# A change to a kernel

A Trainium2 kernel in raw Bass. Each change is traced through the code before it is run; then its result is given, and at the end why.

## The inputs

From the reference program:

~~~python
D_MODEL = 1024
BATCH = 1
SEQ = 512
DEPTH = 2
CHUNK = 64
HGRN_BLOCK = 16
SB_BLOCK = 128
N_EVEN = (DEPTH + 1) // 2
N_ODD = DEPTH // 2
A_HEADS = 4
A_DK = 128
A_DV = 128
A_QK = A_HEADS * A_DK
A_V = A_HEADS * A_DV
B_HEADS = 4
B_HD = 128
B_WIDTH = B_HEADS * B_HD
P_EVEN = 2 * A_QK + 2 * A_V + 3 * B_WIDTH
MIX_EVEN = A_V + B_WIDTH
C_HEADS = 8
C_DQK = 64
C_DV = 128
C_QK = C_HEADS * C_DQK
C_V = C_HEADS * C_DV
C_CONV = 4
P_ODD = 2 * C_QK + 2 * C_V + 2 * C_HEADS
FFN_DIM = 2816
FFN_CONV = 3
EPS = 1e-6
DEPTH_2 = 1
HEAD_DIM = 64
N_HEADS = D_MODEL // HEAD_DIM
N_HEADS_A = N_HEADS // 2
N_HEADS_B = N_HEADS - N_HEADS_A
DILATED_CONFIGS = ((128, 1), (512, 4), (2048, 16))
BLOCK = 128
KV_RANK = D_MODEL // 8
IDX_HEADS = 8
IDX_DIM = 64
IDX_SCALE = (IDX_HEADS * IDX_DIM) ** -0.5
TOPK_MAX = 256
D_FF = -(-8 * D_MODEL // (3 * 256)) * 256
D_IN = sum(SPLITS)
_drawn_inputs = setup_inputs
def setup_inputs(seed=0):
    out = dict(first_inputs(seed))
    for name, value in second_inputs(seed + 1).items():
        if name != "x":
            out[name + "_2"] = value
    return out
def setup_inputs(seed=0):
    import zlib
    import numpy as np
    out = dict(_drawn_inputs(seed))
    spreads = {}
    factors = {'norm_mix_g': 4.187,
     'norm_ffn_g': 4.337,
     'hgrn_norm_g': 7.382,
     'odd_conv_b': 7.48,
     'odd_norm_g': 8.0,
     'ffn_conv_b': 5.152,
     'b_ada_2': 3.361,
     'g_attn_2': 3.771,
     'kv_norm_g_2': 8.0,
     'g_ffn_2': 8.0,
     'g_final_2': 2.791}
    for name, (base, spread) in spreads.items():
        noise = np.random.default_rng([zlib.crc32(name.encode()), seed]).standard_normal(out[name].shape)
        drawn = base * np.exp(spread * noise) if base else spread * noise
        out[name] = jnp.asarray(drawn.astype(out[name].dtype))
    for name, factor in factors.items():
        out[name] = (out[name] * factor).astype(out[name].dtype)
    return out
~~~

## The kernel

This version passes the check below. Parts that the changes do not touch are left out, as marked.

~~~python
from contextlib import ExitStack
import numpy as np
import concourse.bass as bass
from concourse import mybir
F32 = mybir.dt.float32
F32R = mybir.dt.float32r
U8 = mybir.dt.uint8
ALU = mybir.AluOpType
ACT = mybir.ActivationFunctionType
ds = bass.ds
P = 128
D = 1024
T = 512
KT = D // P
NTB = T // P
FF = 2816
FT = FF // P
EPS = 1e-6
CHUNK = 1024
RAW = 2
SPL = 4
TRI = sum(T - P * i for i in range(NTB))
NEG = -1e30
TAKEN = -3e38
TOPK = min(256, T // 4)
# ... lines 26 to 29 left out
COL = {}
NCOL = 0
for _name, _n in COLS:
    COL[_name] = NCOL
    NCOL += _n
# ... lines 35 to 41 stand in the diff
_g = (1, 1, 1, 1)
for _name, _n, _u in PHASES:
    N0[_name], G0[_name] = NCHUNK, _g
    NCHUNK += _n
    _g = tuple(a + b for a, b in zip(_g, _u))
ADA_EARLY = 16
ADA_SLOTS = 4
WARM = (2, 4, 4, 8)
DOWN = (8, 8, 6)
OFF_I = [0, 512, 1024, 896]
OFF_J = [896, 1024, 512, 0]
BANK_I = [(0, 0), (1, 0), (2, 0), (1, 384)]
BANK_J = [(1, 384), (2, 0), (1, 0), (0, 0)]
def slopes():
# ... lines 56 to 66 stand in the diff
NCONST = 0
for _name, _n in CONST:
    CST[_name] = NCONST
    NCONST += _n
NMASK = 11
def constants():
    p = np.arange(128)[:, None]
    f = np.arange(128)[None, :]
    c = np.zeros((128, NCONST), np.float32)
    c[:, CST["ident"]:][:, :128] = (p == f)
    c[:, CST["ones"]:][:, :128] = 1.0
    c[:, CST["neg_incl"]:][:, :128] = -(p >= f).astype(np.float32)
# ... lines 79 to 81 left out
    u = np.arange(512)[None, :]
    dist = p + 384 - u
    c[:, CST["dist"]:][:, :512] = dist
    mult = (dist >= 0) * ((dist <= 128).astype(int) + (dist % 4 == 0) + (dist % 16 == 0))
    c[:, CST["logmult"]:][:, :512] = np.where(mult > 0, np.log(np.maximum(mult, 1)), NEG)
# ... lines 87 to 99 left out
class Link:
# ... lines 101 to 106 left out
    def inside(self, i, per):
        self.base = self.n
        self.n = self.base + i * per
    def left(self, count, per):
        self.n = self.base + count * per
def build(nc, x_in, wstream, adastream, c_in, cols_in, const_in, mask_in, gatew_in, wiw_in, wuk_in, wuv_in, out):
    with ExitStack() as ctx:
        def sem(name):
            return ctx.enter_context(nc.semaphore(name))
        def sb(name, shape, dt=F32, where=ctx):
            return where.enter_context(nc.sbuf_tensor(name, shape, dt))
# ... lines 118 to 121 left out
        ada_raw = sb("ada_raw", [P, ADA_SLOTS, CHUNK])
        cols = sb("cols", [P, NCOL])
        cact = sb("c_act", [P, 2, D])
# ... lines 125 to 133 left out
        rms = sb("rms", [P, 32])
        rst = sb("rstd", [P, 32])
        work = sb("work", [P, 4, T])
        G = [ctx.enter_context(nc.psum_tensor(f"gemm{i}", [P, T], F32)) for i in range(4)]
        M = [ctx.enter_context(nc.psum_tensor(f"mix{i}", [P, T], F32)) for i in range(4)]
        normps = M[2]
        rstdps = M[3]
        def const(name, n=128, rows=P):
            return cst[0:rows, CST[name]:CST[name] + n]
        def col(name, i=0, n=1):
            return cols[:, ds(COL[name] + i, n)]
        with ExitStack() as r:
            Hhi = sb("h_hi", [P, KT, T], F32R, r)
            Hlo = sb("h_lo", [P, KT, T], F32R, r)
# ... lines 148 to 164 left out
        with ExitStack() as r:
            sb("o_over_h", [P, 2 * KT * T], F32, r)
            NUM = ada_raw[:].rearrange("p s (a t) -> p (s a) t", t=T)
            OE = sb("o_e", [P, 2, TRI], F32, r)
            OW = sb("o_w", [P, 2, TRI], F32, r)
# ... lines 170 to 185 left out
                GF = sb("o_gf", [8, T], F32, gates)
            with ExitStack() as gates:
                GMR = sb("o_gm_hilo", [PAIR, T], F32R, gates)
                GIR = sb("o_gi_hilo", [PAIR, T], F32R, gates)
        with ExitStack() as r:
# ... lines 191 to 215 stand in the diff
        mask_loaded = sem("mask_loaded")
        c_loaded = [sem(f"c_loaded{m}") for m in range(2)]
        small_loaded = sem("small_loaded")
        raw_loaded = [sem(f"raw_loaded{i}") for i in range(RAW)]
        ada_first = [sem(f"ada_first{i}") for i in range(KT)]
# ... lines 221 to 226 left out
        pe_done = sem("pe_done")
        gfree = [sem(f"gemm_free{i}") for i in range(4)]
# ... lines 229 to 237 left out
        hhi_ready = sem("h_hi_tiles")
        h_ready = sem("h_tiles")
# ... lines 240 to 247 left out
        def sig(name):
            if name not in S:
                S[name] = sem(name)
            return S[name]
# ... lines 252 to 257 left out
        def _(sp):
            for m in range(2):
                sp.dma_start(X[:, 2 * m:2 * m + 2, :], x_in[:, 2 * m:2 * m + 2, :]).then_inc(x_loaded[m], 16)
            def ada(a, slot):
                sp.wait_ge(ada_used, a - ADA_SLOTS + 1)
                sp.dma_start(ada_raw[:, slot, :], adastream[ds(a, 1)].rearrange("a p n -> p (a n)")).then_inc(ada_loaded[slot], 16)
            def weights(n, slot, wait):
                if wait:
                    sp.wait_ge(w_split, n - RAW + 1)
                sp.dma_start(raw[:, slot, :], wstream[ds(n, 1)].rearrange("a p n -> p (a n)")).then_inc(raw_loaded[slot], 16)
# ... lines 268 to 287 left out
            sp.wait_ge(h_ready, KT * 5)
            ahead(34, 45, 25)
            first = 4 * 45 + 2 * RAW
# ... lines 291 to 320 left out
        def _(pe):
# ... lines 322 to 325 left out
            def tile_chunk(n, s, bank, uses):
                pe.wait_ge(w_split, n + 1)
                pe.wait_ge(gfree[bank], uses)
                for k in range(KT):
                    mm = three(G[bank][:], whi[s][:, k * P:(k + 1) * P], wlo[s][:, k * P:(k + 1) * P],
                               Hhi[:, k, :], Hlo[:, k, :], k == 0, k == KT - 1)
                mm.then_inc(pe_done, 1)
            def token_body(n, s0, uses, between=None):
                for u in range(4):
                    if u and between is not None:
                        between(u)
                    s = (s0 + u) % SPL
                    pe.wait_ge(w_split, n + u + 1)
                    for j in range(NTB):
                        if u == 0:
                            pe.wait_ge(gfree[j], uses[j])
                        for kk in range(2):
                            k = 2 * u + kk
                            a, b = Hhi[:, k, j * P:(j + 1) * P], Hlo[:, k, j * P:(j + 1) * P]
                            wh, wl = whi[s][:, kk * T:(kk + 1) * T], wlo[s][:, kk * T:(kk + 1) * T]
                            pe.matmul(G[j][:], a, wh, start=(k == 0), stop=False)
                            pe.matmul(G[j][:], a, wl, start=False, stop=False)
                            mm = pe.matmul(G[j][:], b, wh, start=False, stop=(k == KT - 1))
                    mm.then_inc(pe_done, 1)
# ... lines 350 to 364 left out
            def tiles(phase, bodies, done=0, wide=2):
                if done == 0 and phase in FILL:
                    first_tiles(phase, FILL[phase], wide)
                    for u in range(wide, 4):
                        tile_chunk(N0[phase] + u, (N0[phase] + u) % SPL, u, G0[phase][u])
                    first = 1
                else:
                    first = 0
                if bodies > first:
                    with pe.Fori(first, bodies) as i:
                        for u in range(4):
                            tile_chunk(4 * i + N0[phase] + 4 * done + u, (N0[phase] + u) % SPL, u, i + G0[phase][u] + done)
# ... lines 377 to 435 left out
            def stick_z(h):
                bk = G if h % 2 == 0 else M
# ... lines 438 to 448 left out
            def stick_r(h):
                bk = G if h % 2 == 0 else M
# ... lines 451 to 460 left out
            def stick_o(h):
                bk = G if h % 2 == 0 else M
# ... lines 463 to 468 left out
            def level(L):
                bk = M
# ... lines 471 to 560 left out
            def mscores(h):
                rows = slice(64 * (h % 2), 64 * (h % 2) + 64)
# ... lines 563 to 643 left out
            def index_logits(h):
                rows = slice(64 * (h % 2), 64 * (h % 2) + 64)
                bk = M if h % 2 else G
                if h == 0:
                    for u in range(4):
                        pe.wait_ge(gfree[u], G0["attn_in"][u])
# ... lines 650 to 652 left out
                if h >= 2:
                    pe.wait_ge(sig("ix_relu"), h - 1)
                for j in range(NTB):
                    b, o = BANK_J[j]
                    mm = pe.matmul(bk[b][:, o:o + P * (j + 1)], T2[rows, h // 2, j * P:(j + 1) * P], T2[rows, 4, 0:P * (j + 1)],
# ... lines 658 to 661 left out
            for j in range(NTB):
                mm = pe.transpose(M[3][:, 8 * j:8 * j + 8], wirow[:, j * P:(j + 1) * P], const("ident")[0:8, 0:8])
            mm.then_inc(sig("wi_t"), 1)
            for h in range(1, 8):
                index_logits(h)
            pe.wait_ge(sig("ckv_sq"), 1)
            pe.wait_ge(sig("ix_relu"), 8)
# ... lines 669 to 754 stand in the diff
            down("down2", 2)
            norm(6)
        @block.vector
        def _(dve):
            link = Link(dve, dve_step)
            diags = [0]
            def product_sum(w, c, start, total):
                dve.tensor_tensor_reduce(w, w, c, 1.0, start, ALU.mult, ALU.add, total).then_inc(ada_used, 1)
            def ada_chunks(q, turn, us, c):
                if us[0] == 0:
                    dve.wait_ge(mod_added, q - 3)
                for u in us:
                    dve.wait_ge(ada_loaded[u], 16 * turn + 16)
                    product_sum(ada_raw[:, u, :], c, 0.0, modsum[:, u:u + 1])
                if us[-1] == 3:
                    dve.wait_ge(ada_used, 4 * q + 4)
                    dve.tensor_tensor(modv[:, ds(4 * q, 4)], modsum[:], cols[:, ds(4 * q + COL["ada_b"], 4)], ALU.add).then_inc(mod_added, 1)
            C1, C2 = cact[:, 0, :], cact[:, 1, :]
            def residual(n, m, bank, gate):
                dve.wait_ge(pe_done, n + 1)
                dve.scalar_tensor_tensor(out=X[:, ds(m, 1), :].rearrange("p a t -> p (a t)"), in0=G[bank][:], scalar=modv[:, ds(gate + m, 1)],
                                         in1=X[:, ds(m, 1), :].rearrange("p a t -> p (a t)"), op0=ALU.mult, op1=ALU.add).then_inc(gfree[bank], 1)
            def add_square(r, m, slot, first):
# ... lines 778 to 794 left out
            def norm(r, fill, g, shift_scale, first_gain=None):
# ... lines 796 to 816 left out
                def low(k):
                    dve.wait_ge(hhi_ready, KT * fill + k + 1)
                    b = shift_scale[0] + k
                    dve.scalar_tensor_tensor(out=Hlo[:, k, :], in0=work[:, k % 4, :], scalar=modv[:, b:b + 1],
                                             in1=Hhi[:, k, :].bitcast(F32), op0=ALU.add, op1=ALU.subtract).then_inc(h_ready, 1)
# ... lines 822 to 827 left out
            for bank in range(4):
                dve.memset(rms[:, bank:bank + 1], 0.0).then_inc(gfree[bank], 1)
# ... lines 830 to 863 left out
            def stick_p(h):
                bk = G if h % 2 == 0 else M
# ... lines 866 to 876 left out
                    ins = dve.tensor_tensor(PP[:, h % 2, o], PP[:, h % 2, o], const("after"), ALU.mult)
# ... lines 878 to 900 left out
            def copies(L):
                bk = M
# ... lines 903 to 931 left out
                    ins = dve.tensor_scalar(work[:, h, j * P:(j + 1) * P], const("ident"), rst[:, 4 * h + j:4 * h + j + 1], None, ALU.mult)
# ... lines 933 to 1085 left out
            def mweight_sum(h):
# ... lines 1087 to 1091 left out
                dve.tensor_tensor(total[:, 3 * P:T], total[:, 3 * P:T], w[:, OFF_I[3]:OFF_I[3] + P], ALU.add).then_inc(sig("mwsum"), 1)
# ... lines 1093 to 1097 left out
            def variances(turn, heads):
                dve.wait_ge(sig("mabs"), turn)
# ... lines 1100 to 1102 left out
                dve.tensor_tensor(GB[:], GB[:], M[2][0:8, :], ALU.add).then_inc(sig("mvar"), 1)
            def inverses(turn, pair):
                dve.wait_ge(sig("mrms"), turn)
                link(dve.reciprocal(GM[:], GA[:]))
                pair_rows(pair, GM[:]).then_inc(sig("minv"), 1)
            def normed_head(h):
                dve.wait_ge(sig("minv_bc"), h + 1)
                dve.wait_ge(sig("my"), h + 1)
                if h >= 4:
                    dve.wait_ge(h_ready, KT * 4 + h - 3)
                dve.tensor_tensor(work[:, h % 4, :], NUM[:, h, :], M[1 + 2 * (h % 2)][:], ALU.mult).then_inc(sig("mixo"), 1)
# ... lines 1114 to 1144 left out
            normed_x(4, col("final_g", 0, 8), bank=M[1], done=True)
            dve.wait_ge(small_loaded, 112)
            dve.tensor_copy(wi_hi[:], wi_f[:]).then_inc(sig("wi_hi"), 1)
            dve.wait_ge(sig("wi_hi"), 1)
            dve.tensor_tensor(wi_lo[:], wi_f[:], wi_hi[:].bitcast(F32), ALU.subtract).then_inc(sig("wi_split"), 1)
            def seg(j, n=None):
                return slice(OFF_J[j], OFF_J[j] + (P * (j + 1) if n is None else n))
            dve.wait_ge(sig("wi_ready"), 1)
            for h in range(8):
                dve.wait_ge(sig("ix_relu"), h + 1)
                if h >= 1:
                    dve.wait_ge(sig("ix_add"), h)
# ... lines 1157 to 1165 stand in the diff
            rms_n[0] += 1
            inverse_rms(4, rms_n[0])
            spread(0)
            for j in range(NTB):
# ... lines 1170 to 1242 stand in the diff
            norm(6, 8, col("g_ffn", 0, 8), (120, 128))
            ffn("ffn2", 2, None)
            down("down2", 6, 136)
            normed_x(7, col("g_final", 0, 8))
        @block.scalar
        def _(act):
# ... lines 1249 to 1251 left out
            def square(m, slot):
                act.activation(sqt[:, slot, :], X[:, ds(m, 1), :].rearrange("p a t -> p (a t)"), ACT.Square).then_inc(sq_ready, 1)
            def norm(r, fill, shift, table=None):
                nrm[0] += 1
                act.wait_ge(norm_sum, nrm[0])
                act.activation(rms[:, 0:4], normps[:, 0:4], ACT.Sqrt, bias=col("eps"), scale=1.0 / D).then_inc(rms_ready, 1)
# ... lines 1258 to 1260 left out
            def high_tiles(shift):
                for k in range(KT):
                    act.wait_ge(t_ready, scaled[0] + k + 1)
                    act.activation(Hhi[:, k, :], work[:, k % 4, :], ACT.Identity, bias=modv[:, shift + k:shift + k + 1]).then_inc(hhi_ready, 1)
                scaled[0] += KT
            act.dma_start(cact[:, 0, :], c_in[:, 0, :]).then_inc(c_loaded[0], 16)
# ... lines 1267 to 1269 left out
            act.dma_start(cols[:], cols_in).then_inc(cols_loaded, 16)
# ... lines 1271 to 1273 left out
            act.dma_start(cact[:, 1, :], c_in[:, 1, :]).then_inc(c_loaded[1], 16)
            act.wait_ge(c_loaded[0], 16)
            act.activation(cact[:, 0, :], cact[:, 0, :], ACT.Silu).then_inc(cact_ready, 1)
# ... lines 1277 to 1286 left out
            act.activation(rms[:, 0:4], normps[:, 0:4], ACT.Sqrt, bias=col("eps"), scale=1.0 / D).then_inc(rms_ready, 1)
            for k in range(KT):
                act.wait_ge(sig("first_gain"), k + 1)
                act.wait_ge(sig("first_scaled"), k + 1)
                if k >= 4:
                    act.wait_ge(h_ready, k - 3)
                link(act.activation(work[:, k % 4, :], XN[:, k, :], ACT.Identity, scale=acol[:, k:k + 1], bias=modv[:, k:k + 1]))
                act.activation(Hhi[:, k, :], work[:, k % 4, :], ACT.Copy).then_inc(hhi_ready, 1)
            act.wait_ge(c_loaded[1], 16)
            act.activation(cact[:, 1, :], cact[:, 1, :], ACT.Silu).then_inc(cact_ready, 1)
            def empty(c, tile, scale=1.0):
                act.wait_ge(pe_done, N0["even_in"] + c + 1)
                act.activation(PT[:, tile, :], G[c % 4][:], ACT.Copy, scale=scale).then_inc(gfree[c % 4], 1)
            for c in range(8):
                empty(c, 8 + c)
            for u in range(4):
                act.wait_ge(gfree[u], G0["even_in"][u] + 2)
# ... lines 1304 to 1306 left out
            act.activation(rms[:, 30:31], cols[:, 0:1], ACT.Copy).then_inc(sig("lvl_qk"), 1)
            act.activation(KP[:], KK[:], ACT.Copy).then_inc(sig("kp_init"), 1)
# ... lines 1309 to 1312 left out
            for u in range(4):
                act.wait_ge(gfree[u], G0["even_in"][u] + 3)
# ... lines 1315 to 1319 left out
            def stick_soft(h):
                bk = G if h % 2 == 0 else M
# ... lines 1322 to 1330 left out
            def stick_weights(h):
                bk = G if h % 2 == 0 else M
# ... lines 1333 to 1373 left out
            def squares(r, phase, gain=None):
                act.preload_act_table(ACT.Sqrt)
                with act.Fori(0, 2) as i:
                    for u in range(4):
# ... lines 1378 to 1380 left out
                        if gain is not None:
                            act.wait_ge(gsq_added, 4 * i + u + 1)
                            act.activation(work[:, u % 2, :], X[:, ds(4 * i + u, 1), :].rearrange("p a t -> p (a t)"), ACT.Square,
                                           scale=cols[:, ds(4 * i + gain + u, 1)]).then_inc(gsq_ready, 1)
            squares(1, "even_out")
            norm(1, 2, 24, ACT.Gelu_apprx_tanh)
            def ffn(phase, f, taps, bias):
                with act.Fori(0, 11) as i:
                    for jj in range(2):
# ... lines 1390 to 1393 left out
                        if taps is not None:
                            act.activation(y, G[2 * jj][:], ACT.Identity, bias=cols[:, ds(j + bias, 1)],
                                           scale=cols[:, ds(j + taps + 2 * FT, 1)]).then_inc(y_ready, 1)
# ... lines 1397 to 1411 left out
            with act.Fori(0, 2) as i:
                for u in range(4):
# ... lines 1414 to 1416 left out
                    act.activation(y, G[u][:], ACT.Identity, bias=cols[:, ds(c + COL["oconv_b"], 1)],
                                   scale=cols[:, ds(c + COL["oconv_w"] + 24, 1)]).then_inc(sig("oy"), 1)
# ... lines 1419 to 1429 left out
            act.activation(GE[:], GE[:], ACT.Ln, bias=1.0).then_inc(sig("gate_soft"), 1)
            act.wait_ge(sig("gate_m"), 1)
            act.activation(GE[:], GE[:], ACT.Exp, scale=-1.0).then_inc(sig("gate_scans"), 1)
            with act.Fori(0, 2) as i:
                act.wait_ge(pe_done, 4 * i + N0["odd_in"] + 12)
                for j in range(4):
                    act.activation(OV[:, j, ds(512 * i, 512)], G[j][:], ACT.Copy).then_inc(gfree[j], 1)
            def decays(h):
                act.wait_ge(sig("mexpo"), h + 1)
                act.activation(OE[:, h % 2, :], OE[:, h % 2, :], ACT.Exp).then_inc(sig("mexp"), 1)
            def numerators(h):
# ... lines 1441 to 1444 left out
                act.activation(NUM[:, h, :], G[3][:], ACT.Copy).then_inc(sig("mnum"), 1)
            def gate_out(c):
                act.wait_ge(pe_done, N0["odd_in"] + 16 + c + 1)
# ... lines 1448 to 1451 left out
            def roots(turn):
                act.wait_ge(sig("mvar"), turn)
                act.activation(GA[:], GB[:], ACT.Sqrt, scale=1.0 / P).then_inc(sig("mrms"), 1)
            def head_high(h):
                act.wait_ge(sig("mixo"), h + 1)
                act.activation(Hhi[:, h, :], work[:, h % 4, :], ACT.Copy).then_inc(hhi_ready, 1)
# ... lines 1458 to 1477 left out
            act.wait_ge(pe_done, N0["idx_in"])
            act.dma_start(wi_f[:], wiw_in).then_inc(small_loaded, 16)
            act.dma_start(DL[:], const_in[:, CST["dist"]:CST["dist"] + 1024]).then_inc(small_loaded, 16)
            act.dma_start(wuk[:], wuk_in).then_inc(small_loaded, 16)
            act.dma_start(wuv[:], wuv_in).then_inc(small_loaded, 16)
            def root():
                nrm[0] += 1
                act.wait_ge(norm_sum, nrm[0])
                act.activation(rms[:, 0:4], normps[:, 0:4], ACT.Sqrt, bias=col("eps"), scale=1.0 / D).then_inc(rms_ready, 1)
            root()
            act.wait_ge(sig("second_mean"), 1)
            act.activation(rms[:, 8:12], rst[:, 4:8], ACT.Sqrt, bias=col("eps"), scale=1.0 / D).then_inc(rms_ready, 1)
            high_tiles(96)
            for c in range(6):
                act.wait_ge(pe_done, N0["idx_in"] + c + 1)
                if c == 5:
                    link(act.activation(sqt[:, 0, :], G[1][:], ACT.Square))
                act.activation(T2[:, c, :], G[c % 4][:], ACT.Copy).then_inc(gfree[c % 4], 1)
            act.activation(rms[:, 30:31], cols[:, 0:1], ACT.Copy).then_inc(sig("ckv_sq"), 1)
            act.wait_ge(sig("wi_mm"), 1)
            act.activation(wirow, M[0][0:8, :], ACT.Copy, scale=IDX_SCALE).then_inc(sig("wi_rows"), 1)
            act.wait_ge(sig("wi_t"), 1)
            act.activation(wi[:], M[3][:, 0:32], ACT.Copy).then_inc(sig("wi_ready"), 1)
            for h in range(8):
                bk = M if h % 2 else G
# ... lines 1503 to 1568 stand in the diff
            squares(6, "down2")
            root()
    return nc
def tile_chunks(w):
    m = w.shape[1] // 128
    return w.reshape(8, 128, m, 128).transpose(2, 1, 0, 3).reshape(m, 128, 1024)
def token_chunks(w):
    g = w.shape[1] // 512
    return w.reshape(4, 2, 128, g, 512).transpose(3, 0, 2, 1, 4).reshape(4 * g, 128, 1024)
def down_chunks(w):
    t = w.reshape(FT, 128, 8, 128).transpose(2, 1, 0, 3)
    out = np.zeros((8, 3, 128, 8, 128), w.dtype)
    out[:, 0], out[:, 1], out[:, 2, :, :6] = t[:, :, 0:8], t[:, :, 8:16], t[:, :, 16:22]
    return out.reshape(24, 128, 1024)
def pair_tiles(w):
    return w.reshape(D, 2, FT, 128).transpose(0, 2, 1, 3).reshape(D, 2 * FF)
def prepare(i):
    w = i["even_w_in"][0]
    qa, fa, ia, ga, qb, kb, vb = [w[:, 512 * n:512 * n + 512] for n in range(7)]
    o = i["odd_w_in"][0]
    b = i["w_in_2"][0]
    b_qa, b_ka, b_va, b_qb = [b[:, 512 * n:512 * n + 512] for n in range(4)]
    ckv, qi, ki, wi = b[:, 2048:2176], b[:, 2176:2688], b[:, 2688:2752], b[:, 2752:2760]
    chunks = [tile_chunks(np.concatenate([qa, fa, ga, qb, kb], 1)), token_chunks(np.concatenate([ia, vb], 1)),
# ... lines 1593 to 1599 stand in the diff
    def ada(a):
        return a.T.reshape(48, 128, 1024)
    adastream = np.concatenate([ada(i["ada_w"][0]), ada(i["ada_w"][1]), ada(i["w_ada_2"][0])], 0)
    adastream[0:16] = adastream[0:16].reshape(2, 8, 128, 1024).transpose(1, 0, 2, 3).reshape(16, 128, 1024)
    crow = np.stack([i["c"].reshape(1024), i["c_2"].reshape(1024)])
    cols = np.zeros((128, NCOL), np.float32)
    def put(name, v):
        v = np.asarray(v, np.float32).reshape(-1, 128).T
        cols[:, COL[name]:COL[name] + v.shape[1]] = v
    put("ada_b", np.concatenate([i["ada_b"].reshape(-1), i["b_ada_2"].reshape(-1)]))
# ... lines 1610 to 1613 left out
    cols[:, COL["eps"]] = EPS
    cols[0:8, COL["gate_b"]] = i["odd_gate_b"][0, 0:8]
    cols[0:8, COL["gate_b"] + 1] = i["odd_gate_b"][0, 8:16]
    c, m = constants()
    def small(w_):
        n = w_.shape[1]
        return np.ascontiguousarray(w_.reshape(8, 128, n).transpose(1, 0, 2).reshape(128, 8 * n))
    gates = np.zeros((D, GW), o.dtype)
    gates[:, 0:8], gates[:, 32:40] = o[:, 3072:3080], o[:, 3080:3088]
    return {
# ... lines 1624 to 1631 stand in the diff
    from concourse.bass_utils import run_bass_kernel_spmd
    nc = bacc.Bacc("TRN2", target_bir_lowering=False, num_devices=1, dynamic_dma_scratch_size=2048)
    arrays = prepare({name: np.asarray(value) for name, value in inputs.items()})
    args = {name: nc.dram_tensor(name, a.shape, mybir.dt.from_np(a.dtype), kind="ExternalInput").ap() for name, a in arrays.items()}
    out = nc.dram_tensor("out", (P, KT, T), F32, kind="ExternalOutput").ap()
    build(nc, out=out, **args)
    result = run_bass_kernel_spmd(nc, [arrays], core_ids=[0]).results[0]["out"]
    return np.ascontiguousarray(result.transpose(1, 0, 2).reshape(D, T).T.reshape(1, T, D))
~~~

## The check

Each version is built for the chip and then run in the instruction-level simulator with its race detector on. The run must end, and the outputs must be finite and agree with the reference within bounds. A version can fail by a data race, a semaphore race, a deadlock, NaN or inf, wrong values, a read of memory that it has not written, or a refusal by the build. The simulator fills memory that was never written with NaN and refuses most reads of bytes that still belong to an earlier tile.

## Change 1, to the kernel above

~~~diff
--- before.py
+++ after.py
@@ -35,7 +35,7 @@
 PHASES = [("even_in", 28, (7, 7, 7, 7)), ("even_out", 8, (2, 2, 2, 2)), ("ffn0", 44, (11, 11, 11, 11)),
           ("down0", 24, (2, 2, 2, 2)), ("odd_in", 24, (4, 4, 4, 4)), ("odd_out", 8, (2, 2, 2, 2)),
           ("ffn1", 44, (11, 11, 11, 11)), ("down1", 24, (2, 2, 2, 2)), ("idx_in", 6, (2, 2, 1, 1)),
-          ("attn_in", 16, (4, 4, 4, 4)), ("attn_out", 8, (2, 2, 2, 2)), ("ffn2", 44, (11, 11, 11, 11)),
+          ("attn_in", 16, (5, 5, 3, 3)), ("attn_out", 8, (2, 2, 2, 2)), ("ffn2", 44, (11, 11, 11, 11)),
           ("down2", 24, (2, 2, 2, 2))]
 N0, G0 = {}, {}
 NCHUNK = 0
@@ -56,11 +56,14 @@
     s = 2.0 ** (-8.0 * (np.arange(N_HEADS, dtype=np.float32) + 1.0) / N_HEADS)
     return [float(v) for v in s[0::2]], [float(v) for v in s[1::2]]
 SLOPE_A, SLOPE_B = slopes()
-QLI = [0, 1, 2, 3, 4, 6, 7, 8]
+PAIR_J = [[(1, 384), (2, 0), (1, 0), (0, 0)], [(4, 384), (2, 256), (4, 0), (3, 0)]]
+SCORE_ORDER = [(0, 3), (1, 3), (0, 1), (1, 2), (0, 2), (1, 1), (0, 0), (1, 0)]
+PIECES = [((0, 0, 0),), ((0, 1, 0), (0, 3, 384)), ((1, 0, 0),), ((1, 1, 0), (1, 3, 384)), ((0, 2, 0), (1, 2, 256))]
 IDX_SCALE = 512.0 ** -0.5
 GW = 40
 PAIR = 40
 EARLY_HEADS = 6
+EARLY_ROUNDS = 6
 CONST = [("ident", 128), ("ones", 128), ("neg_incl", 128), ("neg_ones", 128), ("after", 128),
          ("neg", 128), ("zero", 128), ("dist", 512), ("logmult", 512), ("sel", 1024), ("selcol", 64)]
 CST = {}
@@ -191,25 +194,26 @@
             sb("b_over_h", [P, 2 * KT * T], F32, r)
             T2 = sb("b_t2", [P, 18, T], F32, r)
             VA = sb("b_va", [P, NTB, T], F32, r)
-            CT = sb("b_ct", [P, NTB, P], F32, r)
             SC = sb("b_score", [P, TRI], F32, r)
             DL = sb("b_dist", [P, 1024], F32, r)
-            BI = sb("b_bias", [P, 2, TRI], F32, r)
-            Z = sb("b_z", [P, 2, TRI], F32, r)
-            PS = sb("b_pt", [P, TRI], F32, r)
-            OL = sb("b_ol", [P, T], F32, r)
+            BI = sb("b_bias", [P, 4, TRI], F32, r)
+            zmem = ada_raw[:].rearrange("p s n -> p (s n)")
+            Z = [zmem[:, TRI * i:TRI * i + TRI] for i in range(3)] + [cact[:].rearrange("p m n -> p (m n)")[:, 0:TRI]]
+            PS = sb("b_pt", [P, 2, TRI], F32, r)
+            VB = work
+            SB5 = M + [G[3]]
             wuk = sb("b_wuk", [P, 4, P], F32, r)
-            wuv = sb("b_wuv", [P, 8, 64], F32, r)
-            wi_f = sb("b_wif", [P, 64], F32, r)
+            wuv = sb("b_wuv", [P, T], F32, r)
+            wi_f = BI[:, 0, 0:64]
             wi_hi = sb("b_wihi", [P, 64], F32R, r)
             wi_lo = sb("b_wilo", [P, 64], F32R, r)
             wi = sb("b_wi", [P, 32], F32, r)
-            wirow = OL[0:8, :]
+            wirow = PS[0:8, 0, 0:T]
             top8 = sb("b_top8", [P, 24], F32, r)
-            mx = sb("b_mx", [P, 8], F32, r)
-            nmx = sb("b_nmx", [P, 8], F32, r)
-            rsm = sb("b_rsm", [P, 8], F32, r)
-            sm = sb("b_sm", [P, 8], F32, r)
+            mx = sb("b_mx", [P, 16], F32, r)
+            nmx = sb("b_nmx", [P, 16], F32, r)
+            rsm = sb("b_rsm", [P, 16], F32, r)
+            sm = sb("b_sm", [P, 16], F32, r)
         const_in_sem = sem("const_loaded")
         x_loaded = [sem(f"x_loaded{m}") for m in range(4)]
         cols_loaded = sem("cols_loaded")
@@ -669,86 +673,80 @@
             for j in range(NTB):
                 mm = pe.matmul(normps[:, j:j + 1], sqt[:, 0, j * P:(j + 1) * P], const("ones")[:, 0:1], start=True, stop=True)
             mm.then_inc(norm_sum, 1)
-            tiles("attn_in", 1)
+            def attn_tiles(first):
+                for u in range(4):
+                    tile_chunk(N0["attn_in"] + first + u, (N0["attn_in"] + u) % SPL, u, G0["attn_in"][u] + first // 4)
+            attn_tiles(0)
             bc[0] += 1
             bcast(rstdps, bc[0])
-            tiles("attn_in", 2, done=1)
-            token_body(N0["attn_in"] + 12, N0["attn_in"] + 12, [g + 3 for g in G0["attn_in"]])
+            attn_tiles(4)
             pe.wait_ge(sig("ckv_n"), 1)
+            for u in range(4):
+                pe.matmul(M[u][:], wuk[:, u, :], T2[:, 5, :], start=True, stop=True).then_inc(sig("kb_mm"), 1)
             for j in range(NTB):
-                mm = pe.transpose(M[1][:, j * P:(j + 1) * P], T2[:, 5, j * P:(j + 1) * P], const("ident"))
-            mm.then_inc(sig("ckv_t"), 1)
-            for h in range(8):
-                rows = slice(64 * (h % 2), 64 * (h % 2) + 64)
-                if h == 0:
-                    pe.wait_ge(gfree[0], G0["attn_out"][0])
-                    pe.wait_ge(gfree[1], G0["attn_out"][1])
+                pe.wait_ge(sig("kb_copied"), j + 1)
+                pe.matmul(M[j][:], T2[:, 5, j * P:(j + 1) * P], wuv[:], start=True, stop=True).then_inc(sig("vb_mm"), 1)
+            token_body(N0["attn_in"] + 8, N0["attn_in"] + 8, [g + 2 for g in G0["attn_in"]])
+            def scores(p):
+                if p == 0:
+                    pe.wait_ge(sig("vb_copied"), 4)
+                    pe.wait_ge(gfree[3], G0["attn_out"][3])
+                else:
+                    if p == 4:
+                        pe.wait_ge(gfree[1], G0["attn_out"][1])
+                    pe.wait_ge(sig("att_z"), 2 * p)
+                q0, k0 = (10, 14) if p < 4 else (6, 0)
+                for a, j in SCORE_ORDER:
+                    rows = slice(64 * a, 64 * a + 64)
+                    b, o = PAIR_J[a][j]
+                    if (a, j) == (1, 1):
+                        pe.wait_ge(sig("att_half"), p + 1)
+                    mm = pe.matmul(SB5[b][:, o:o + P * (j + 1)], T2[rows, q0 + p % 4, j * P:(j + 1) * P],
+                                   T2[rows, k0 + p % 4, 0:P * (j + 1)], start=True, stop=True)
+                    if (a, j) == (0, 1):
+                        mm.then_inc(sig("att_half"), 1)
+                    if j == 0:
+                        mm.then_inc(sig(f"att_s{a}"), 1)
+            def turn(p, pieces):
+                for c in pieces:
+                    n = 5 * p + c
+                    pe.wait_ge(sig("att_p"), 2 * p + (1 if c < 2 else 2))
+                    if n < 2:
+                        pe.wait_ge(gfree[n], G0["attn_out"][n])
+                    else:
+                        pe.wait_ge(sig("att_c"), n - 1)
+                    for a, i, o in PIECES[c]:
+                        z = Z[(2 * p + a) % 4]
+                        for j in range(i, NTB):
+                            mm = pe.transpose(G[n % 2][:, o + P * (j - i):o + P * (j - i) + P],
+                                              z[:, OFF_J[j] + i * P:OFF_J[j] + (i + 1) * P], const("ident"))
+                    mm.then_inc(sig("att_t"), 1)
+            def values(p):
+                if p == 0:
                     pe.wait_ge(gfree[2], G0["attn_out"][2])
-                    pe.wait_ge(gfree[3], G0["attn_out"][3])
-                if h >= 4:
-                    pe.wait_ge(sig("ql_copied"), h - 3)
-                pe.matmul(G[h % 4][:], wuk[rows, h // 2, :], T2[rows, 6 + h // 2, :], start=True, stop=True).then_inc(sig("ql_mm"), 1)
-            def scores(g):
-                if g == 0:
-                    pe.wait_ge(sig("qa_scaled"), 1)
-                    pe.wait_ge(sig("ckv_tok"), 1)
-                    pe.wait_ge(sig("ql_copied"), 8)
                 else:
-                    pe.wait_ge(sig("att_z"), g)
-                h = g % 8
-                rows = slice(64 * (h % 2), 64 * (h % 2) + 64)
-                for j in range(NTB):
-                    b, o = BANK_J[j]
-                    out_ap = M[b][:, o:o + P * (j + 1)]
-                    if g < 8:
-                        q, k = T2[rows, 10 + h // 2, j * P:(j + 1) * P], T2[rows, 14 + h // 2, 0:P * (j + 1)]
-                    else:
-                        q, k = T2[:, QLI[h], j * P:(j + 1) * P], T2[:, 5, 0:P * (j + 1)]
-                    mm = pe.matmul(out_ap, q, k, start=True, stop=True)
-                mm.then_inc(sig("att_s"), 1)
-            def turn(g):
-                pe.wait_ge(sig("att_p"), g + 1)
-                if g >= 1:
-                    pe.wait_ge(sig("att_c"), g)
+                    pe.wait_ge(h_ready, 56 + p)
+                pe.wait_ge(sig("att_c"), 5 * p + 5)
+                v = VA if p < 4 else VB
                 for i in range(NTB):
-                    b, o = BANK_I[i]
-                    for j in range(i, NTB):
-                        mm = pe.transpose(G[b][:, o + P * (j - i):o + P * (j - i) + P],
-                                          Z[:, g % 2, OFF_J[j] + i * P:OFF_J[j] + (i + 1) * P], const("ident"))
-                mm.then_inc(sig("att_t"), 1)
-            def values(g):
-                pe.wait_ge(sig("att_c"), g + 1)
-                h = g % 8
-                if g < 8:
-                    rows = slice(64 * (h % 2), 64 * (h % 2) + 64)
-                    if h % 2 == 0 and h >= 2:
-                        pe.wait_ge(h_ready, 56 + h // 2)
-                    for i in range(NTB):
-                        mm = pe.matmul(G[3][rows, i * P:T], VA[:, i, 64 * h:64 * h + 64], PS[:, OFF_I[i]:OFF_I[i] + T - P * i],
-                                       start=(i == 0), stop=(i == NTB - 1))
-                else:
-                    if h >= 1:
-                        pe.wait_ge(sig("att_l"), h)
-                    for i in range(NTB):
-                        mm = pe.matmul(M[3][:, i * P:T], CT[:, i, :], PS[:, OFF_I[i]:OFF_I[i] + T - P * i],
-                                       start=(i == 0), stop=(i == NTB - 1))
-                mm.then_inc(sig("att_o"), 1)
-            def unlatent(h):
-                pe.wait_ge(sig("att_l"), h + 1)
-                rows = slice(64 * (h % 2), 64 * (h % 2) + 64)
-                if h % 2 == 0:
-                    pe.wait_ge(h_ready, 56 + 4 + h // 2)
-                pe.matmul(G[3][rows, :], wuv[:, h, :], OL[:], start=True, stop=True).then_inc(sig("att_u"), 1)
+                    for a in range(2):
+                        h = 2 * (p % 4) + a
+                        mm = pe.matmul(G[2][64 * a:64 * a + 64, i * P:T], v[:, i, 64 * h:64 * h + 64],
+                                       PS[:, a, OFF_I[i]:OFF_I[i] + T - P * i], start=(i == 0), stop=(i == NTB - 1))
+                        if i == NTB - 1:
+                            mm.then_inc(sig(f"att_o{a}"), 1)
             scores(0)
+            for u in range(2):
+                tile_chunk(N0["attn_in"] + 12 + u, (N0["attn_in"] + u) % SPL, u, G0["attn_in"][u] + 3)
             scores(1)
-            for g in range(16):
-                turn(g)
-                if g >= 9:
-                    unlatent(g - 9)
-                if g + 2 < 16:
-                    scores(g + 2)
-                values(g)
-            unlatent(7)
+            for u in range(2):
+                tile_chunk(N0["attn_in"] + 14 + u, (N0["attn_in"] + 2 + u) % SPL, u, G0["attn_in"][u] + 4)
+            for p in range(8):
+                turn(p, (0, 1))
+                if p + 2 < 8:
+                    scores(p + 2)
+                turn(p, (2, 3, 4))
+                values(p)
             tiles("attn_out", 2)
             norm(5)
             tiles("ffn2", 11)
@@ -1157,9 +1155,9 @@
                 for j in range(NTB):
                     w = wi[:, 8 * j + h:8 * j + h + 1]
                     if h == 0:
-                        ins = dve.tensor_scalar(SC[:, seg(j)], Z[:, h % 2, seg(j)], w, None, ALU.mult)
+                        ins = dve.tensor_scalar(SC[:, seg(j)], Z[h % 2][:, seg(j)], w, None, ALU.mult)
                     else:
-                        ins = dve.scalar_tensor_tensor(out=SC[:, seg(j)], in0=Z[:, h % 2, seg(j)], scalar=w, in1=SC[:, seg(j)],
+                        ins = dve.scalar_tensor_tensor(out=SC[:, seg(j)], in0=Z[h % 2][:, seg(j)], scalar=w, in1=SC[:, seg(j)],
                                                        op0=ALU.mult, op1=ALU.add)
                 ins.then_inc(sig("ix_add"), 1)
             dve.wait_ge(sig("ix_add"), 8)
@@ -1170,73 +1168,78 @@
                 o = OFF_J[j] + P * j
                 ins = dve.copy_predicated(SC[:, o:o + P], masks[:, 8, :], const("neg"))
             link(ins)
+            def largest(rounds):
+                with dve.Fori(0, rounds) as i:
+                    link.inside(i, 2)
+                    for j in range(1, NTB):
+                        ins = dve.max(top8[:, 8 * j - 8:8 * j], SC[:, seg(j)])
+                    link(ins)
+                    dve.tensor_copy(rms[:, 31:32], cols[:, 0:1])
+                    for j in range(1, NTB):
+                        ins = dve.match_replace(SC[:, seg(j)], top8[:, 8 * j - 8:8 * j], SC[:, seg(j)], TAKEN)
+                    link(ins)
+                link.left(rounds, 2)
+            largest(EARLY_ROUNDS)
             dve.wait_ge(rstd_bc, diags[0])
             link(dve.tensor_tensor(T2[:, 5, :], T2[:, 5, :], rstdps[:], ALU.mult))
             dve.tensor_scalar(T2[:, 5, :], T2[:, 5, :], col("kv_g"), None, ALU.mult).then_inc(sig("ckv_n"), 1)
-            with dve.Fori(0, TOPK // 8) as i:
-                link.inside(i, 2)
-                for j in range(1, NTB):
-                    ins = dve.max(top8[:, 8 * j - 8:8 * j], SC[:, seg(j)])
-                link(ins)
-                dve.tensor_copy(rms[:, 31:32], cols[:, 0:1])
-                for j in range(1, NTB):
-                    ins = dve.match_replace(SC[:, seg(j)], top8[:, 8 * j - 8:8 * j], SC[:, seg(j)], TAKEN)
-                link(ins)
-            link.left(TOPK // 8, 2)
+            largest(TOPK // 8 - EARLY_ROUNDS)
             dve.tensor_scalar(SC[:, seg(0)], SC[:, seg(0)], 0.5 * NEG, NEG, ALU.is_lt, ALU.mult)
             for j in range(1, NTB):
                 ins = dve.tensor_scalar(SC[:, seg(j)], SC[:, seg(j)], 0.5 * TAKEN, NEG, ALU.is_gt, ALU.mult)
             link(ins)
             def bias(g):
                 if g < 8:
-                    dve.scalar_tensor_tensor(out=BI[:, g % 2, 0:T], in0=DL[:, 0:T], scalar=-SLOPE_A[g], in1=DL[:, T:2 * T],
+                    dve.scalar_tensor_tensor(out=BI[:, g % 4, 0:T], in0=DL[:, 0:T], scalar=-SLOPE_A[g], in1=DL[:, T:2 * T],
                                              op0=ALU.mult, op1=ALU.add).then_inc(sig("att_b"), 1)
                 else:
                     for j in range(NTB):
-                        ins = dve.scalar_tensor_tensor(out=BI[:, g % 2, seg(j)], in0=DL[:, 384 - P * j:T], scalar=-SLOPE_B[g - 8],
+                        ins = dve.scalar_tensor_tensor(out=BI[:, g % 4, seg(j)], in0=DL[:, 384 - P * j:T], scalar=-SLOPE_B[g - 8],
                                                        in1=SC[:, seg(j)], op0=ALU.mult, op1=ALU.add)
                     ins.then_inc(sig("att_b"), 1)
             def logits(g):
-                dve.wait_ge(sig("att_s"), g + 1)
+                q = 4 * (g % 4)
+                dve.wait_ge(sig(f"att_s{g % 2}"), g // 2 + 1)
                 dve.wait_ge(sig("att_b"), g + 1)
-                if g >= 2:
-                    dve.wait_ge(sig("att_t"), g - 1)
+                if g >= 4:
+                    dve.wait_ge(sig("att_t"), 5 * (g // 2 - 2) + 5)
                 for j in range(NTB):
-                    b, o = BANK_J[j]
-                    bi = BI[:, g % 2, 384 - P * j:T] if g < 8 else BI[:, g % 2, seg(j)]
-                    ins = dve.tensor_tensor_reduce(Z[:, g % 2, seg(j)], M[b][:, o:o + P * (j + 1)], bi, 1.0, TAKEN, ALU.add, ALU.max,
-                                                   mx[:, 4 * (g % 2) + j:4 * (g % 2) + j + 1])
+                    b, o = PAIR_J[g % 2][j]
+                    bi = BI[:, g % 4, 384 - P * j:T] if g < 8 else BI[:, g % 4, seg(j)]
+                    ins = dve.tensor_tensor_reduce(Z[g % 4][:, seg(j)], SB5[b][:, o:o + P * (j + 1)], bi, 1.0, TAKEN, ALU.add, ALU.max,
+                                                   mx[:, q + j:q + j + 1])
                 ins.then_inc(sig("att_z"), 1)
                 dve.wait_ge(sig("att_z"), g + 1)
-                dve.tensor_scalar(nmx[:, 4 * (g % 2):4 * (g % 2) + 4], mx[:, 4 * (g % 2):4 * (g % 2) + 4], -1.0, None, ALU.mult).then_inc(sig("att_m"), 1)
+                dve.tensor_scalar(nmx[:, q:q + 4], mx[:, q:q + 4], -1.0, None, ALU.mult).then_inc(sig("att_m"), 1)
             def normalise(g):
                 dve.wait_ge(sig("att_e"), g + 1)
-                q = slice(4 * (g % 2), 4 * (g % 2) + 4)
-                link(dve.reciprocal(rsm[:, q], sm[:, q]))
+                q = 4 * (g % 4)
+                link(dve.reciprocal(rsm[:, q:q + 4], sm[:, q:q + 4]))
                 for j in range(NTB):
-                    ins = dve.tensor_scalar(Z[:, g % 2, seg(j)], Z[:, g % 2, seg(j)], rsm[:, 4 * (g % 2) + j:4 * (g % 2) + j + 1], None, ALU.mult)
+                    ins = dve.tensor_scalar(Z[g % 4][:, seg(j)], Z[g % 4][:, seg(j)], rsm[:, q + j:q + j + 1], None, ALU.mult)
                 ins.then_inc(sig("att_p"), 1)
             def pair_low(k):
                 dve.wait_ge(hhi_ready, KT * 7 + k + 1)
-                dve.tensor_tensor(Hlo[:, k, :], G[3][:], Hhi[:, k, :].bitcast(F32), ALU.subtract).then_inc(h_ready, 1)
-            bias(0)
-            bias(1)
+                dve.tensor_tensor(Hlo[:, k, :], G[2][:], Hhi[:, k, :].bitcast(F32), ALU.subtract).then_inc(h_ready, 1)
+            for g in range(4):
+                bias(g)
             logits(0)
-            bias(2)
             logits(1)
-            bias(3)
             normalise(0)
-            for g in range(16):
-                if g % 2 == 0 and 2 <= g <= 8:
-                    pair_low(g // 2 - 1)
-                if g + 1 < 16:
-                    normalise(g + 1)
-                if g % 2 == 0 and g >= 10:
-                    pair_low(g // 2 - 1)
-                if g + 2 < 16:
-                    logits(g + 2)
-                if g + 4 < 16:
-                    bias(g + 4)
+            normalise(1)
+            logits(2)
+            logits(3)
+            for p in range(8):
+                if p + 2 < 8:
+                    bias(2 * p + 4)
+                    bias(2 * p + 5)
+                if p >= 1:
+                    pair_low(p - 1)
+                for a in range(2):
+                    if p + 1 < 8:
+                        normalise(2 * p + 2 + a)
+                    if p + 2 < 8:
+                        logits(2 * p + 4 + a)
             pair_low(7)
             clear_squares()
             residual_tiles("attn_out", 5, 112)
@@ -1503,66 +1506,63 @@
                 act.wait_ge(sig("ix_mm"), h + 1)
                 if h >= 2:
                     act.wait_ge(sig("ix_add"), h - 1)
-                act.activation(Z[:, h % 2, 0:512], bk[0][:], ACT.Relu)
-                act.activation(Z[:, h % 2, 512:1024], bk[1][:], ACT.Relu)
-                act.activation(Z[:, h % 2, 1024:TRI], bk[2][:, 0:256], ACT.Relu).then_inc(sig("ix_relu"), 1)
+                act.activation(Z[h % 2][:, 0:512], bk[0][:], ACT.Relu)
+                act.activation(Z[h % 2][:, 512:1024], bk[1][:], ACT.Relu)
+                act.activation(Z[h % 2][:, 1024:TRI], bk[2][:, 0:256], ACT.Relu).then_inc(sig("ix_relu"), 1)
             nrm[0] += 1
             act.wait_ge(norm_sum, nrm[0])
             act.activation(rms[:, 0:4], normps[:, 0:4], ACT.Sqrt, bias=col("eps"), scale=1.0 / P).then_inc(rms_ready, 1)
-            with act.Fori(0, 3) as i:
-                for u in range(4):
-                    act.wait_ge(pe_done, 4 * i + N0["attn_in"] + u + 1)
-                    act.activation(T2[:, ds(4 * i + 6 + u, 1), :].rearrange("p a t -> p (a t)"), G[u][:], ACT.Copy).then_inc(gfree[u], 1)
-            act.wait_ge(pe_done, N0["attn_in"] + 16)
+            def evict(chunk, bank, tile, scale=1.0):
+                act.wait_ge(pe_done, N0["attn_in"] + chunk + 1)
+                act.activation(T2[:, tile, :], G[bank][:], ACT.Copy, scale=scale).then_inc(gfree[bank], 1)
+            for u in range(4):
+                evict(u, u, 10 + u, 0.125)
+            for u in range(4):
+                evict(4 + u, u, 14 + u)
+            for u in range(4):
+                act.wait_ge(sig("kb_mm"), u + 1)
+                act.activation(T2[:, u, :], M[u][:], ACT.Copy).then_inc(sig("kb_copied"), 1)
+            for j in range(NTB):
+                act.wait_ge(sig("vb_mm"), j + 1)
+                act.activation(VB[:, j, :], M[j][:], ACT.Copy).then_inc(sig("vb_copied"), 1)
+            act.wait_ge(pe_done, N0["attn_in"] + 12)
             for j in range(4):
                 act.activation(VA[:, j, :], G[j][:], ACT.Copy).then_inc(gfree[j], 1)
-            for u in range(4):
-                act.wait_ge(gfree[u], G0["attn_out"][u])
-            act.activation(T2[:, 10:14, :], T2[:, 10:14, :], ACT.Copy, scale=0.125).then_inc(sig("qa_scaled"), 1)
-            act.wait_ge(sig("ckv_t"), 1)
-            act.activation(CT[:].rearrange("p j r -> p (j r)"), M[1][:], ACT.Copy).then_inc(sig("ckv_tok"), 1)
-            for h in range(8):
-                act.wait_ge(sig("ql_mm"), h + 1)
-                act.activation(T2[:, QLI[h], :], G[h % 4][:], ACT.Copy, scale=0.125).then_inc(sig("ql_copied"), 1)
             def exps(g):
                 act.wait_ge(sig("att_m"), g + 1)
                 for j in range(NTB):
                     o = slice(OFF_J[j], OFF_J[j] + P * (j + 1))
-                    q = 4 * (g % 2) + j
-                    ins = act.activation(Z[:, g % 2, o], Z[:, g % 2, o], ACT.Exp, bias=nmx[:, q:q + 1], accum_out=sm[:, q:q + 1])
+                    q = 4 * (g % 4) + j
+                    ins = act.activation(Z[g % 4][:, o], Z[g % 4][:, o], ACT.Exp, bias=nmx[:, q:q + 1], accum_out=sm[:, q:q + 1])
                 ins.then_inc(sig("att_e"), 1)
-            def copy_turned(g):
-                act.wait_ge(sig("att_t"), g + 1)
-                if g >= 1:
-                    act.wait_ge(sig("att_o"), g)
-                act.activation(PS[:, 0:512], G[0][:], ACT.Copy)
-                act.activation(PS[:, 512:1024], G[1][:], ACT.Copy)
-                act.activation(PS[:, 1024:TRI], G[2][:, 0:256], ACT.Copy).then_inc(sig("att_c"), 1)
-            def latent_out(h):
-                act.wait_ge(sig("att_o"), 8 + h + 1)
-                if h >= 1:
-                    act.wait_ge(sig("att_u"), h)
-                act.activation(OL[:], M[3][:], ACT.Copy).then_inc(sig("att_l"), 1)
+            def copy_turned(p):
+                if p >= 1:
+                    act.wait_ge(sig("att_o0"), p)
+                    act.wait_ge(sig("att_o1"), p)
+                for c in range(5):
+                    n = 5 * p + c
+                    act.wait_ge(sig("att_t"), n + 1)
+                    if c < 4:
+                        dst = PS[:, c // 2, 512 * (c % 2):512 * (c % 2) + 512]
+                        ins = act.activation(dst, G[n % 2][:], ACT.Copy)
+                    else:
+                        ins = act.activation(PS[:, :, 1024:TRI], G[n % 2][:].rearrange("p (a t) -> p a t", a=2), ACT.Copy)
+                    ins.then_inc(sig("att_c"), 1)
             def pair_high(k):
-                if k < 4:
-                    act.wait_ge(sig("att_o"), 2 * k + 2)
-                else:
-                    act.wait_ge(sig("att_u"), 2 * (k - 4) + 2)
-                act.activation(Hhi[:, k, :], G[3][:], ACT.Copy).then_inc(hhi_ready, 1)
+                act.wait_ge(sig("att_o0"), k + 1)
+                act.wait_ge(sig("att_o1"), k + 1)
+                act.activation(Hhi[:, k, :], G[2][:], ACT.Copy).then_inc(hhi_ready, 1)
             exps(0)
             exps(1)
-            for g in range(16):
-                if g >= 9:
-                    latent_out(g - 9)
-                if g % 2 == 0 and 2 <= g <= 8:
-                    pair_high(g // 2 - 1)
-                copy_turned(g)
-                if g % 2 == 0 and g >= 10:
-                    pair_high(g // 2 - 1)
-                if g + 2 < 16:
-                    exps(g + 2)
-            latent_out(7)
-            pair_high(7)
+            for u in range(4):
+                evict(12 + u, u % 2, 6 + u, 0.125)
+            for p in range(8):
+                if p + 1 < 8:
+                    exps(2 * p + 2)
+                copy_turned(p)
+                if p + 1 < 8:
+                    exps(2 * p + 3)
+                pair_high(p)
             squares(5, "attn_out")
             norm(5, 8, 120, ACT.Silu)
             ffn("ffn2", 2, None, None)
@@ -1593,7 +1593,7 @@
               tile_chunks(i["even_w_out"][0]), tile_chunks(pair_tiles(i["ffn_w_in"][0])), down_chunks(i["ffn_w_out"][0]),
               tile_chunks(o[:, 0:1024]), token_chunks(o[:, 1024:2048]), tile_chunks(o[:, 2048:3072]),
               tile_chunks(i["odd_w_out"][0]), tile_chunks(pair_tiles(i["ffn_w_in"][1])), down_chunks(i["ffn_w_out"][1]),
-              tile_chunks(np.concatenate([qi, ki, ki, ckv, b_qb, b_qa, b_ka], 1)), token_chunks(b_va),
+              tile_chunks(np.concatenate([qi, ki, ki, ckv, b_qa, b_ka], 1)), token_chunks(b_va), tile_chunks(b_qb),
               tile_chunks(i["w_out_2"][0]), tile_chunks(pair_tiles(i["w_gu_2"][0])), down_chunks(i["w_down_2"][0])]
     wstream = np.concatenate(chunks, 0)
     assert wstream.shape[0] == NCHUNK
@@ -1624,8 +1624,8 @@
         "x_in": np.ascontiguousarray(i["x"][0].T.reshape(8, 128, 512).transpose(1, 0, 2)),
         "wstream": wstream, "adastream": adastream, "c_in": np.ascontiguousarray(np.broadcast_to(crow, (128, 2, 1024))), "cols_in": cols, "const_in": c, "mask_in": m,
         "gatew_in": small(gates), "wiw_in": small(wi),
-        "wuk_in": np.ascontiguousarray(i["w_uk_2"][0].reshape(4, 128, 128).transpose(1, 0, 2)),
-        "wuv_in": np.ascontiguousarray(i["w_uv_2"][0].transpose(1, 0, 2)),
+        "wuk_in": np.ascontiguousarray(i["w_uk_2"][0].reshape(4, 128, 128).transpose(2, 0, 1)),
+        "wuv_in": np.ascontiguousarray(i["w_uv_2"][0].transpose(1, 0, 2).reshape(128, 512)),
     }
 def kernel(**inputs):
     import concourse.bacc as bacc
~~~

### Trace

1. Hunks in order.
- `PHASES`: `attn_in` gemm uses become (5,5,3,3), still 16 chunks.
- Tables: `QLI` goes; `PAIR_J`, `SCORE_ORDER`, `PIECES` and `EARLY_ROUNDS` come.
- Buffers: `Z` becomes four views of `ada_raw` and `cact`; `BI` has four slots, `PS` two; `VB = work`, `SB5 = M + [G[3]]`; `wi_f` lies in `BI`, `wirow` in `PS`; `CT` and `OL` go; the statistics have 16 columns.
- PE: the latent query path is replaced by up-projected K (M banks to T2 0–3) and V (`VB`); scores, turns and values go by pairs.
- DVE: the index sum uses the new `Z`; top-k is split 6 + rest; bias, logits, normalise and `pair_low` are reindexed.
- ACT: relu, evictions, exps, turned copies and `pair_high` are reindexed.
- Host: `b_qb` moves last; `wuk_in` and `wuv_in` are re-laid.

2. Gemm counts. Chunks 0–3 and 4–7 use each bank once, the token body uses each once, and 12–15 use banks 0,1,0,1. That gives 5,5,3,3. The waits are `G0`, `G0+1`, `g + 2`, then `+3` and `+4` for banks 0 and 1; `evict` and the VA copy free each use once. Weight slots: chunk 14 takes (N0+2)%4, which is (N0+14)%4. These agree, and `pe_done` still rises 16 times.

3. Host layout. Chunks 0–3 are qa, evicted to T2 10–13 at 0.125; 4–7 are ka, to 14–17; 8–11 are va; 12–15 are qb, to 6–9 at 0.125. The old product contracted `wuk[rows, h//2, :]` over head dims to rank, so the array was [d', pair, r]; `transpose(2, 0, 1)` gives [r, pair, d'], the stationary operand for K = Σr w·ckv. `wuv` as [r, 64h+d] gives V with tokens on partitions. The algebra is the same, with 0.125 applied once.

4. Do the new Z bytes still have an owner? Three slices of 1280 end at 3840 of 4096 columns; the fourth takes 1280 of `cact`'s 2048. `ahead(34, 45, 25)` sits with `first = 4 * 45 + 2 * RAW`, so eleven quartets from 25 would reach 35, the last of 144/4, by the end of ffn1; its body is left out. The DVE closes each quartet with `dve.wait_ge(ada_used, 4 * q + 4)`. The relu comes after idx_in, behind DVE norm output. On that reading `ada_raw` and `cact` are dead.

5. `work` as `VB`: the norm's work tiles reach Hlo before idx_in reads them. A visible DVE line puts an identity scaled by `rst` in `work`; the printed header for it is missing, but `bcast` precedes the K matmuls in PE order. ACT writes `VB` only after `vb_mm`, later on PE still. The next writer is norm 5, after `values(7)`. `wi_f` is read by `wi_lo` on DVE before `bias(0)` overwrites it; `wirow` is transposed before `copy_turned(0)`.

6. M banks. The index relus end before normps is written (`ix_relu`, 8). DVE reads rstdps before `ckv_n`; PE waits for that before writing M[0..3]. V into M[j] waits `kb_copied` j+1. `scores(0)` waits `vb_copied` 4 and the final `gfree[3]`. T2 0–3 are overwritten after all index logits on PE.

7. Score banks. Pair half 0: j3 in M0, j2 and j0 in M1, j1 in M2[0:256]. Half 1: j3 in M3, j2 and j0 in G3, j1 in M2[256:512]. M2 is shared by row tiles 0–63 and 64–127, which the Trainium skill's PSUM page says may not write one bank at once. Issue order alone would not stop it; `pe.wait_ge(sig("att_half"), p + 1)` before (1,1) waits for (0,1)'s completion. Can DVE read M2 for half 0 while (1,1) writes? `att_s0` is on (0,0), issued after (1,1), and the skill's TensorE page says matmuls complete in program order. Only (1,0), in G3, may remain. The second start clears only bits; nothing accumulates there.

8. Reuse: `scores(p)` waits `att_z` 2p, thus both logits of pair p−1. At p=4 the `gfree[1]` wait covers the last eviction, u=3 on bank 1, which is behind u=0..2 on ACT's FIFO.

9. Turns. For n≥2, `att_c` n−1 means piece n−2, the same bank, is copied. n=0 and 1 wait the final gfree counts. Piece 1 puts i=1 at 0 and i=3 at 384, copied to 512 and 896, matching OFF_I; piece 4 puts both i=2 blocks at 1024 through the two-half view. Z slot reuse: logits 4 wait `att_t` 5, logits 15 wait 30; the last users, pairs 0 and 5, are complete then.

10. Values. G[2] takes partitions 0–63 and 64–127, different quadrants, so two open groups do not clear each other's bits; i=0 covers all 512 columns. `h_ready` 56+p means `pair_low(p-1)` has read G[2]; `copy_turned(p)` waits both `att_o` counts before changing PS.

11. Is there a cycle? Start: chunk 14 waits `evict(12)`, after exps 0 and 1, which need logits 0 and 1, which need only `scores(0)`. Middle, p=3: PE turns 15,16 need att_p 7 (DVE trip 2 gave 8); `scores(5)` needs att_z 10, given by trip 2's logits 8 and 9; turns 17–19 need ACT copies, after exps 8, whose logits came in trip 2. `values(3)` needs `pair_low(2)`, first in trip 3 after biases, which needs `pair_high(2)` and `values(2)`. DVE's logits 10 need `att_t` 20, which needs copies but not `values(3)`. Last, p=7: turns 35,36 need att_p 15 and turns 37–39 need att_p 16, both from trip 6; ACT copies and raises the last tile; `pair_low(7)` follows the loop. No cycle.

12. Small statistics: sm/mx slot g%4 is rewritten by g+4, after `normalise(g)` waited `att_e`. BI slot reuse comes on DVE after the `att_z` wait in its logits, and `att_b` orders the read. `largest` runs 6 and 10 rounds, 16 together; `left` carries the link count between them.

13. Does attn_out meet a busy bank? PE has waited att_c 40, freeing G0 and G1; att_p 16 shows G3 was read. G2, u=2, needs `pair_low(7)`; `first_tiles(..., wide=2)` would start with two banks and the last Hlo tile is the event that frees G2, though FILL and its body are left out.

14. Space: BI +10240, Z −10240, PS +5120, CT and OL −4096, wi_f −256, statistics +128: +896 bytes. The total cannot be formed from the printed lines. Operands are legal: one PSUM input per DVE instruction, no GpSimd PSUM use.

15. No fault follows from the steps. The riskiest access is the two row tiles in M2, closed by the `att_half` wait; remaining doubt is the unseen ada schedule, FILL and space. The forecast is that the version passes.

Verdict before the run: it passes the check (chance of passing: 82 in 100).

### Result

The version passed the check. It also gave the right result on a Trainium2 chip.

## Why change 1 passed

A near version failed with a data race:

~~~text
PsumBankConflict: PSUM bank conflict (core 0): PE WRITE(mix2) and the earlier PE WRITE(mix2) both use PSUM bank 6, partitions 0-31, and nothing orders them: the earlier instruction is PE instruction #5846 and engine PE is only synchronized with PE instructions through #5843. PSUM collision: two Tensor Engine matmuls from different row tiles (stationary operands at SBUF partitions 0 and 64, tiling mode 64x128) write the same PSUM bank quadrant (partitions 0-127 and 0-127) without ordering. The PE array runs different row tiles of one tiling mode concurrently; on trn2 this is NRT error 1004 (PSUM_COLLISION) at 4 or more fp32 columns per matmul and silently wrong sums at 1-2 columns.
[cut]
~~~

From that version to this one:

~~~diff
--- before.py
+++ after.py
@@ -700,6 +700,10 @@
                     rows = slice(64 * a, 64 * a + 64)
                     b, o = PAIR_J[a][j]
+                    if (a, j) == (1, 1):
+                        pe.wait_ge(sig("att_half"), p + 1)
                     mm = pe.matmul(SB5[b][:, o:o + P * (j + 1)], T2[rows, q0 + p % 4, j * P:(j + 1) * P],
                                    T2[rows, k0 + p % 4, 0:P * (j + 1)], start=True, stop=True)
+                    if (a, j) == (0, 1):
+                        mm.then_inc(sig("att_half"), 1)
                     if j == 0:
                         mm.then_inc(sig(f"att_s{a}"), 1)
~~~

The place most likely to break is PSUM tensor `M[2]` (mix2). `PAIR_J` puts tile (0, 1) at `(2, 0)` and tile (1, 1) at `(2, 256)`, and each is 256 columns wide. Their stationary operands start at partitions 0 and 64 (`rows = slice(64 * a, 64 * a + 64)`), so they are different row tiles writing one bank. In `SCORE_ORDER`, (0, 1) is issued third and (1, 1) sixth.

The deciding rule is in the PSUM page and in the message: different row tiles of one tiling mode may not write one bank quadrant without ordering, and issue order does not provide it. The increment on (0, 1) and `pe.wait_ge(sig("att_half"), p + 1)` before (1, 1) provide it, one increment per pair against `p + 1`.

The near version differs only by lacking these two statements. Its message names two PE writes to mix2 from partitions 0 and 64. PE was synchronized through #5843 when #5846 was the earlier write. #5846 is likely the (0, 1) matmul and the unnamed later write (1, 1).

The other shared banks hold tiles of one half only: `M[1]` takes (0, 1)'s neighbours j2 and j0 of half 0, `G[3]` those of half 1.

The trace in hindsight. The forecast was right. Step 7 decided it: it placed both halves in M2, rejected issue order as protection, and closed the hazard with the `att_half` wait, which is what the near version lacks. Recounted: gemm uses 5,5,3,3; four slices of 1280, three ending at 3840; top-k rounds 6 + 10 = 16; `att_t` waits 5 and 30; space 10240 − 10240 + 5120 − 4096 − 256 + 128 = +896 bytes.

Step 4 rested on the body of `ahead`, step 5 on a missing header around the `work` write, and step 13 on `FILL` and its body, all left out. The pass, and the right result on the chip, settle these doubts and the space doubt of step 14 for the inputs run.

To carry over. When a change packs score tiles from stationary operands at partitions 0 and 64, in one tiling mode, into one PSUM bank quadrant, check that a wait that covers the first matmul's completion, or an explicit drain, stands before the second, since issue order on the Tensor Engine does not keep row tiles of one tiling mode apart.
